# A change to a kernel

A Trainium2 kernel in Tile for eight cores. Each change is traced through the code before it is run; then its result is given, and at the end why.

## The inputs

From the reference program:

~~~python
D_MODEL = 2048
BATCH = 1
SEQ = 256
DEPTH = 1
CHUNK = 64
EPS = 1e-6
M_WIDTH = D_MODEL // 2
M_HEADS = 4
M_HEAD_DIM = M_WIDTH // M_HEADS
CONV_WIDTH = 4
S_WIDTH = D_MODEL // 4
S_GROUP = 16
S_GROUPS = S_WIDTH // S_GROUP
S_STATE = 64
STEP_MIN = 1e-3
STEP_MAX = 1e-1
N_BRANCH = 2
IN_COLS = 2 * M_WIDTH + S_WIDTH + N_BRANCH * D_MODEL
FFN_HIDDEN = ((-(-8 * D_MODEL // 3) + 255) // 256) * 256
kernel_name = 'hybrid_mlstm_s5_gated_block'
_first_inputs = setup_float32
_narrow_inputs = setup_float32
~~~

The reference program's inputs, by name, type and shape, before any split over the cores:

~~~text
x: bfloat16 [1, 256, 2048]
norm_mix_g: bfloat16 [1, 2048]
w_in: bfloat16 [1, 2048, 6656]
conv_w: bfloat16 [1, 4, 1024]
conv_b: bfloat16 [1, 1024]
w_q: bfloat16 [1, 4, 256, 256]
w_k: bfloat16 [1, 4, 256, 256]
w_v: bfloat16 [1, 4, 256, 256]
w_if: bfloat16 [1, 3072, 8]
b_if: bfloat16 [1, 8]
mh_norm_g: bfloat16 [1, 1024]
skip: bfloat16 [1, 1024]
w_up_m: bfloat16 [1, 1024, 2048]
s5_a_re: bfloat16 [1, 32, 64]
s5_a_im: bfloat16 [1, 32, 64]
s5_log_step: bfloat16 [1, 32]
s5_b_re: bfloat16 [1, 32, 64, 16]
s5_b_im: bfloat16 [1, 32, 64, 16]
s5_c_re: bfloat16 [1, 32, 16, 64]
s5_c_im: bfloat16 [1, 32, 16, 64]
s5_d: bfloat16 [1, 512]
w_glu: bfloat16 [1, 512, 512]
b_glu: bfloat16 [1, 512]
w_up_s: bfloat16 [1, 512, 2048]
b_gate: bfloat16 [1, 4096]
w_out: bfloat16 [1, 2048, 2048]
norm_ffn_g: bfloat16 [1, 2048]
w_ffn_gate: bfloat16 [1, 2048, 5632]
w_ffn_up: bfloat16 [1, 2048, 5632]
w_ffn_down: bfloat16 [1, 5632, 2048]
norm_final_g: bfloat16 [2048]
~~~

## The kernel

This version passes the check below. Parts that the changes do not touch are left out, as marked.

~~~python
import math
import numpy as np
import ml_dtypes
import concourse.bass as bass
from concourse import mybir
from concourse.libnrt import PhysicalAddress, logical_to_physical_core_id
from concourse.replica_groups import get_dma_mask_from_physical
BF = mybir.dt.bfloat16
F32 = mybir.dt.float32
AF = mybir.ActivationFunctionType
OP = mybir.AluOpType
ALL8 = ("core_a", "core_b", "hbm")
HEAD = ("core_a", "core_b")
EPS = 1e-6
MAGIC = 12582912.0
def input_shard_spec():
    return {
        "conv_w": (None, None, HEAD),
        "conv_b": (None, HEAD),
        "w_q": (None, HEAD, None, None),
        "w_k": (None, HEAD, None, None),
        "w_v": (None, HEAD, None, None),
        "mh_norm_g": (None, ALL8),
        "skip": (None, ALL8),
        "w_up_m": (None, None, ALL8),
        "w_up_s": (None, None, ALL8),
        "s5_a_re": (None, ALL8, None),
        "s5_a_im": (None, ALL8, None),
        "s5_log_step": (None, ALL8),
        "s5_b_re": (None, ALL8, None, None),
        "s5_b_im": (None, ALL8, None, None),
        "s5_c_re": (None, ALL8, None, None),
        "s5_c_im": (None, ALL8, None, None),
        "s5_d": (None, ALL8),
        "w_out": (None, None, ALL8),
        "norm_ffn_g": (None, ALL8),
        "w_ffn_gate": (None, None, ALL8),
        "w_ffn_up": (None, None, ALL8),
        "w_ffn_down": (None, ALL8, None),
    }
def _consts():
    p = np.arange(128)
    r, q = p // 16, p % 16
    maskc = np.zeros((128, 2, 2, 64))
    for j in range(2):
        for i in range(2):
            g = 2 * j + i
            maskc[64 * i:64 * i + 64, 0, j, 16 * g:16 * g + 16] = 1
            maskc[64 * i:64 * i + 64, 1, j, 16 * g:16 * g + 16] = -1
    cb = np.concatenate([np.eye(128), maskc.reshape(128, 256)], axis=1)
    sel2 = (p[:, None] // 8 == p[None, :] // 8).astype(np.float64)
    cf = np.stack([p, 7 + 8 * q, 8 * q + r], axis=1)
    pc = np.zeros((8, 128, 2))
    for c in range(8):
        for s in range(8):
            for o in (0, 64):
                pc[c, o + s * 8 + c // 2, 0] = 1
                pc[c, o + s * 8 + 4 + c // 2, 1] = 1
    f = np.float32
    return cb.astype(ml_dtypes.bfloat16), cf.astype(f), sel2.astype(f), pc.astype(f)
def kernel(tc, ins, outs):
    nc = tc.nc
    out = outs[0]
    V, S, G, T, SP = nc.vector, nc.scalar, nc.gpsimd, nc.tensor, nc.sync
# ... lines 65 to 68 left out
    dpc = nc.inline_tensor(npc, name="pc_tab")
    pid = SP.partition_id()
    par = pid % 2
    hd = pid // 2
    SYNC = mybir.DependencyInfo(mybir.DependencyClass.Sync, mybir.DependencyReason.DATA)
    with (
        tc.sbuf_pool(name="sb", bufs=1) as pool,
        tc.sbuf_pool(name="ra", bufs=1) as pra,
        tc.sbuf_pool(name="rb", bufs=1) as prb_,
        tc.sbuf_pool(name="rc", bufs=1) as prc,
        tc.sbuf_pool(name="tmp", bufs=2) as tmp,
        tc.psum_pool(name="ps", bufs=8) as psp,
    ):
        places = {
            "xs": (pra, 0), "wx": (pra, 8), "xT": (pra, 16), "wg0": (pra, 24), "wg1": (pra, 32), "wop": (pra, 40), "wu": (pra, 44),
            "bu": (pra, 0), "y1": (pra, 2), "y2": (pra, 4), "zz": (pra, 6),
            "lf": (pra, 8), "Fc": (pra, 9), "av": (pra, 10), "Mx": (pra, 11), "e2": (pra, 12), "zt": (pra, 13), "om": (pra, 14), "skx": (pra, 15),
            "wfd0": (pra, 0), "wfd1": (pra, 4), "wfd2": (pra, 8), "wfd3": (pra, 12), "wfd4": (pra, 16), "wfd5": (pra, 20),
            "wf1": (pra, 24),
            "jk0": (prb_, 12), "jk1": (prb_, 14), "jk2": (prb_, 16), "jk3": (prb_, 18), "jk4": (prb_, 4), "jk5": (prb_, 6),
            "wglu": (prb_, 0), "wum": (prb_, 8), "wout": (prb_, 12),
            "hT": (prb_, 12), "db0": (prb_, 0), "db1": (prb_, 2), "db2": (prb_, 4), "db3": (prb_, 6), "gfx": (prb_, 8), "db4": (prb_, 7), "jkf0": (prb_, 10), "jkf1": (prb_, 10), "zg0": (prb_, 16), "zg1": (prb_, 18),
            "ph": (prc, 0), "gt0": (prc, 0), "gt1": (prc, 2), "scm": (prb_, 4), "z1": (prb_, 4), "qa": (prb_, 6), "sky": (prb_, 7), "rd": (prc, 2),
        }
        def sb(shape, dt, name):
            if name in places:
                p, o = places[name]
                return p.tile(shape, dt, name=name, tag=name, offset=o * 1024)
            return pool.tile(shape, dt, name=name)
        def tp(shape, dt, tag):
            return tmp.tile(shape, dt, name=tag, tag=tag)
        cnt = [0]
        def ps(shape, dt=F32):
            cnt[0] += 1
            return psp.tile(shape, dt, name="ps%d" % cnt[0], tag="b")
        def ld(out, in_, eng=None, after=None):
            d = (eng or SP).dma_start(out=out, in_=in_)
            if after is not None:
                tc.add_manual_dep(d.ins, after.ins.name, SYNC, reason="order of loads")
            return d
        with tc.manual_schedule():
            rG = sb([64, 2, 256], BF, "rG")
            rS = sb([64, 8, 256], BF, "rS")
            rM = sb([128, 8, 256], BF, "rM")
            rMg = [sb([128, 8, 2, 128], BF, "rMg%d" % t) for t in range(2)]
            rX = sb([128, 2, 8, 2, 128], BF, "rX")
            rQ = sb([8, 2, 256], BF, "rQ")
            rR = sb([128, 2, 256], BF, "rR")
            dparts = ((0, (0, 1)), (0, (2, 3)), (1, (0, 1)), (1, (2,)), (1, (3,)))
            rD = [sb([128, len(f), 512], BF, "rD%d" % j) for j, (_, f) in enumerate(dparts)]
            rE = sb([128, 8, 256], BF, "rE")
            rO = [sb([128, 8, 256], BF, "rO%d" % j) for j in range(2)]
            xs = sb([128, 2, 2048], BF, "xs")
            xv = ins["x"][0].rearrange("(tt p) d -> p tt d", p=128)
# ... lines 123 to 134 left out
            W = ins["w_in"][0].rearrange("(p k) c -> p k c", k=16)
# ... lines 136 to 158 left out
            for i in range(2):
                ld(wx[:, 8 * i:8 * i + 8, :], W[:, 8 * i:8 * i + 8, bass.ds(pid * 128, 128)])
            ld(wu[:], W[:, :, bass.ds(2048 + pid * 64, 64)])
            ld(cb[:, 128:384], dcb[:, 128:384])
            wq = sb([128, 2, 256], BF, "wq")
# ... lines 164 to 167 left out
            WIF = ins["w_if"][0]
            ld(wif[:, 0:2, :], WIF[bass.ds(hd * 256, 256), :].rearrange("(c p) g -> p c g", p=128))
            ld(wif[:, 2:4, :], WIF[bass.ds(hd * 256 + 1024, 256), :].rearrange("(c p) g -> p c g", p=128))
            ld(wif[:, 4, :], WIF[bass.ds(pid * 128 + 2048, 128), :])
            ld(bifr[:], ins["b_if"][0].rearrange("(g o) -> g o", o=1))
            ld(wop[:, 0:8, :], W[:, 0:8, bass.ds(1024 + pid * 128, 128)])
            ld(wk[:], ins["w_k"][0, 0].rearrange("(c p) e -> p c e", p=128))
            wvv = ins["w_v"][0, 0].rearrange("(c p) e -> p c e", p=128)
            ld(wv[:, :, 0:128], wvv[:, :, bass.ds(par * 128, 128)])
            ld(wv[:, :, 128:256], wvv[:, :, bass.ds(128 - par * 128, 128)])
            bgv = ins["b_gate"][0].rearrange("(b d) -> b d", b=2)
            for b in range(2):
                ld(prB[2 + 2 * b:4 + 2 * b, :], bgv[b, bass.ds(pid * 256, 256)].rearrange("(c p) -> c p", p=128))
            wglu = sb([128, 4, 512], BF, "wglu")
            wum = sb([128, 8, 256], BF, "wum")
            wus = sb([128, 4, 256], BF, "wus")
            xo = sb([128, 2, 256], BF, "xo")
            ident = cb[:, 0:128]
            maskc = cb[:, 128:384].rearrange("p (s j c) -> p s j c", s=2, j=2)
            negI = sb([128, 128], BF, "negI")
            ones = sb([128, 128], BF, "ones")
            mask = sb([128, 384], BF, "mask")
            wide = sb([128, 256], BF, "wide")
            selres = sb([128, 128], BF, "selres")
            iota = sb([128, 256], F32, "iota")
            sel2 = sb([128, 128], F32, "sel2")
            cc_cm = tc.collective(replica_groups=[list(range(8))],
                                  shared_outs=[t[:] for t in (rG, rS, rM, *rMg, rX, rQ, rR, *rD, rE, *rO)], sems=20)
            with cc_cm as cc:
                sems = iter(cc.sems)
                def exch(dst, src, dst_tile, **kw):
                    sem = next(sems)
                    inc = cc.remote_dma_broadcast_einops(dst, src, remote_sem=sem, **kw)
                    cc.wait_inc(sem, inc, acquire=[dst_tile[:]])
                epst = sb([128, 1], F32, "epst")
                hpi = sb([128, 1], F32, "hpi")
                zero = sb([128, 1], F32, "zero")
                onec = sb([128, 1], F32, "onec")
                lne = sb([128, 1], F32, "lne")
                forty = sb([128, 1], F32, "forty")
                tiny = sb([128, 1], F32, "tiny")
                wz = sb([128, 512], BF, "wz")
                xm = sb([128, 2, 260], BF, "xm")
                V.memset(wz[:], 0.0)
                pair = (V.partition_id() // 2) * 2
                pidG = G.partition_id()
                parG = pidG % 2
                for t, v in ((epst, EPS), (hpi, math.pi / 2), (zero, 0.0), (onec, 1.0), (lne, math.log(EPS)), (forty, 40.0), (tiny, 1e-18)):
                    V.memset(t[:], v)
                V.memset(xm[:, :, 0:4], 0.0)
                V.memset(ones[:], 1.0)
                V.tensor_tensor_scan(out=iota[:], data0=onec[:].to_broadcast([128, 256]), data1=onec[:].to_broadcast([128, 256]), initial=-1.0,
                                     op0=OP.mult, op1=OP.add)
                def warm(n):
                    pw_ = ps([128, 512])
                    for _ in range(n):
                        T.matmul(pw_[:, 0:256], lhsT=wz[:, 0:128], rhs=wz[:, 0:256], start=True, stop=True)
# ... lines 225 to 247 left out
                def sumsq(eng, tt, slot, o, n):
                    jk = sb([128, 1024], BF, "jk%d" % jkn[0])
                    jkn[0] += 1
                    xa = xs[:, tt, o:o + n]
                    if eng is S:
                        S.activation(jk[:, 0:n], xa, AF.Square, accum_out=ss[:, tt, slot:slot + 1])
                    else:
                        V.scalar_tensor_tensor(out=jk[:, 0:n], in0=xa, scalar=1.0, in1=xa, op0=OP.mult, op1=OP.mult, accum_out=ss[:, tt, slot:slot + 1])
                def radd(tt):
                    V.tensor_reduce(out=sst[:, tt:tt + 1], in_=ss[:, tt, :], axis=mybir.AxisListType.X, op=OP.add)
                def rnorm(tt):
                    S.activation(r1[:, tt:tt + 1], sst[:, tt:tt + 1], AF.Ln, scale=1.0 / 2048, bias=epst[:])
                    S.activation(r1[:, tt:tt + 1], r1[:, tt:tt + 1], AF.Exp, scale=-0.5)
                def mkdg(tt):
                    V.tensor_scalar(out=dg[:, tt, :], in0=ident, scalar1=r1[:, tt:tt + 1], scalar2=None, op0=OP.mult)
                xsv = xs[:].rearrange("p tt (q k) -> p tt k q", k=16)
                ptb = {}
                def xpose(tt, b):
                    pt = ps([128, 4, 128])
                    for kk in range(4):
                        T.matmul(pt[:, kk, :], lhsT=xsv[:, tt, 4 * b + kk, :], rhs=dg[:, tt, :], start=True, stop=True)
                    ptb[tt, b] = pt
                def evac_dve(tt, b):
                    V.tensor_tensor(out=xT[:, 4 * b:4 * b + 4, tt * 128:tt * 128 + 128], in0=ptb[tt, b][:],
                                    in1=gmf[:, 4 * b:4 * b + 4].unsqueeze(2).to_broadcast([128, 4, 128]), op=OP.mult)
                def evac_act(tt, b):
                    for kk in range(4):
                        k = 4 * b + kk
                        S.activation(xT[:, k, tt * 128:tt * 128 + 128], ptb[tt, b][:, kk, :], AF.Copy, scale=gmf[:, k:k + 1])
# ... lines 277 to 329 left out
                V.tensor_scalar(out=selres[:], in0=iota[:, 0:128], scalar1=cf[:, 2:3], scalar2=None, op0=OP.is_equal)
                toks = [slice(0, 128), slice(128, 256)]
                def proj(dst, w, c0, cn, ks=range(16), tok=slice(0, 256)):
                    for k in ks:
                        T.matmul(dst, lhsT=w[:, k, c0:c0 + cn], rhs=xT[:, k, tok], start=(k == 0), stop=(k == 15))
                pxm = ps([128, 256])
                proj(pxm[:], wx, 0, 128)
                xmo = sb([128, 256], BF, "xmo")
                i_xmo = S.activation(xmo[:], pxm[:], AF.Copy)
                exch(rE[:], xmo[:], rE, repeat="R p f -> S p R f")
                ld(wop[:, 8:16, :], W[:, 8:16, bass.ds(1024 + pid * 128, 128)], after=i_xmo)
                ld(prB[0:1, :], ins["mh_norm_g"][:, :])
# ... lines 342 to 346 left out
                def load_gate(b, k0, k1, after=None):
                    return ld(wg[b][:, k0:k1, :], W[:, k0:k1, bass.ds(2560 + b * 2048 + pid * 256, 256)], after=after)
                load_gate(1, 0, 8)
                load_gate(1, 8, 16)
# ... lines 351 to 382 left out
                for ri in range(2):
                    V.tensor_tensor(out=bb[:, :, ri, :], in0=sB[:, ri, :, :], in1=cfrb, op=OP.mult)
                    V.tensor_tensor(out=u1[:, :, ri, :], in0=sB[:, 1 - ri, :, :], in1=cfib, op=OP.mult)
                V.tensor_copy(xm[:, :, 4:260], rE[:, bass.ds(pair, 2), :])
                V.tensor_tensor(out=bb[:, :, 0, :], in0=bb[:, :, 0, :], in1=u1[:, :, 0, :], op=OP.subtract)
                V.tensor_tensor(out=bb[:, :, 1, :], in0=bb[:, :, 1, :], in1=u1[:, :, 1, :], op=OP.add)
                Z = sb([128, 2, 2, 64], BF, "Z")
                sC2 = sb([64, 2, 2, 64], BF, "sC2")
                G.tensor_copy(sC2[:], sC[:].unsqueeze(2).to_broadcast([64, 2, 2, 64]))
                G.tensor_copy(xo[:], xs[:, :, bass.ds(pidG * 256, 256)])
                pcg = sb([64, 256], BF, "pcg")
                for i in range(2):
# ... lines 395 to 407 left out
                BT = sb([64, 2, 2, 128], BF, "BT")
# ... lines 409 to 413 left out
                CT = sb([128, 3, 2, 64], BF, "CT")
# ... lines 415 to 442 left out
                def drive(j):
                    pbs[j] = ps([128, 2, 256])
                    for ri in range(2):
                        T.matmul(pbs[j][:, ri, :], lhsT=BT[:, j, ri, :], rhs=uT[:], start=True, stop=True)
                    S.activation(bu[:, j, :, :], pbs[j][:], AF.Copy)
                drive(0)
                pg = ps([8, 256])
                for i, s in enumerate((qT[:, 0, :], qT[:, 1, :], kT[:, 0, :], kT[:, 1, :])):
                    T.matmul(pg[:], lhsT=wifs[:, i, :], rhs=s, start=(i == 0), stop=False)
                T.matmul(pg[:], lhsT=wif[:, 4, :], rhs=vT[:], start=False, stop=True)
                gp = sb([8, 2, 256], BF, "gp")
                S.activation(gp[:, 0, :], pg[:], AF.Identity, bias=bif8[:])
# ... lines 455 to 461 left out
                i_gp = V.scalar_tensor_tensor(out=gp[:, 1, :], in0=pg[:], scalar=bif8[:], in1=gp[:, 0, :], op0=OP.add, op1=OP.subtract)
                exch(rG[:].rearrange_multi_partition("(r g) i t -> r g i t", g=8), gp[:], rG, repeat="R g i t -> S R g i t")
                V.tensor_tensor(out=y2[:, 0, :, :], in0=bu[:, 0, :, :], in1=snb[0], op=OP.mult)
                load_gate(0, 0, 8, after=i_gp)
                load_gate(0, 8, 16)
                ld(wus[:], ins["w_up_s"][0].rearrange("(r p) c -> p r c", p=128))
                ld(wglu[:], ins["w_glu"][0].rearrange("(r p) c -> p r c", p=128))
                ld(wum[:], ins["w_up_m"][0].rearrange("(r p) c -> p r c", p=128))
                wout = sb([128, 8, 2, 256], BF, "wout")
                WO = ins["w_out"][0].rearrange("(r j p) c -> p r j c", j=2, p=128)
                ld(wout[:, :, 0, :], WO[:, :, 0, :])
                pB = ps([128, 12], BF)
                T.transpose(pB[:], prB[:], ident[0:12, 0:12])
                pcB = sb([128, 12], F32, "pcB")
                pcH = sb([128, 12], F32, "pcH")
                S.activation(pcB[:], pB[:], AF.Copy)
                G.tensor_scalar(out=pcH[:], in0=pcB[:], scalar1=0.5, scalar2=None, op0=OP.mult)
                s5f = sb([64, 1], F32, "s5f")
                G.tensor_copy(s5f[:], s5d[:])
                proj(po[:], wop, 0, 128, range(8, 14))
                to = sb([128, 256], F32, "to")
                V.tensor_tensor(out=y1[:, 1, :, :], in0=bu[:, 1, :, :], in1=csb[1], op=OP.mult)
                V.tensor_tensor(out=y2[:, 1, :, :], in0=bu[:, 1, :, :], in1=snb[1], op=OP.mult)
                pzr = [None, None]
                def zrot(j):
                    pr_ = ps([128, 2, 256])
                    T.matmul(pr_[:, 0, :], lhsT=ident, rhs=y1[:, j, 0, :], start=True, stop=False)
                    T.matmul(pr_[:, 0, :], lhsT=ident, rhs=y2[:, j, 1, :], start=False, stop=True)
                    T.matmul(pr_[:, 1, :], lhsT=ident, rhs=y1[:, j, 1, :], start=True, stop=False)
                    T.matmul(pr_[:, 1, :], lhsT=negI[:], rhs=y2[:, j, 0, :], start=False, stop=True)
                    pzr[j] = pr_
                zrot(0)
                pif = [None, None]
                def gsum(i):
                    pif[i] = ps([128, 256])
                    for part in range(2):
                        T.matmul(pif[i][:], lhsT=pcg[:, 128 * i:128 * i + 128], rhs=rG[:, part, :], start=(part == 0), stop=(part == 1))
                gsum(1)
                lf = sb([128, 256], F32, "lf")
# ... lines 501 to 524 left out
                def scan(j, ri):
                    mb = mag[:, j:j + 1].to_broadcast([128, 256])
                    V.tensor_tensor_scan(out=zz[:, j, ri, :], data0=mb, data1=pzr[j][:, ri, :], initial=0.0, op0=OP.mult, op1=OP.add)
# ... lines 528 to 558 left out
                py = ps([64, 256])
                T.matmul(py[:], lhsT=CT[:, 0, 0, :], rhs=y1[:, 0, 0, :], start=True, stop=False)
                T.matmul(py[:], lhsT=CT[:, 2, 0, :], rhs=y2[:, 0, 0, :], start=False, stop=False)
                T.matmul(py[:], lhsT=CT[:, 0, 1, :], rhs=y1[:, 1, 0, :], start=False, stop=False)
                T.matmul(py[:], lhsT=CT[:, 2, 1, :], rhs=y1[:, 1, 1, :], start=False, stop=False)
                T.matmul(py[:], lhsT=CT[:, 1, 1, :], rhs=y2[:, 1, 1, :], start=False, stop=False)
                T.matmul(py[:], lhsT=CT[:, 2, 1, :], rhs=y2[:, 1, 0, :], start=False, stop=True)
                V.tensor_tensor(out=scm[:], in0=psc[:], in1=mask[:], op=OP.mult)
                dd0 = sb([128, 384], F32, "dd0")
                S.activation(dd0[:, 0:256], Mx[:], AF.Exp, scale=-1.0, bias=ac[:, 0:1])
                S.activation(dd0[:, 256:384], Mx[:, 128:256], AF.Exp, scale=-1.0, bias=ac[:, 1:2])
                e2 = sb([128, 256], F32, "e2")
                G.tensor_tensor(out=e2[:], in0=Fc[:], in1=Mx[:], op=OP.add)
                gt = [sb([128, 2, 256], F32, "gt%d" % b) for b in range(2)]
                def gate(b, c):
                    S.activation(gt[b][:, c, :], (pg0, pg1)[b][c][:], AF.Tanh, scale=0.5, bias=pcH[:, 2 + 2 * b + c:3 + 2 * b + c])
                ys = sb([64, 256], F32, "ys")
                yw = sb([64, 256], F32, "yw")
                gs = sb([64, 256], BF, "gs")
                sc = sb([128, 384], BF, "sc")
                G.tensor_scalar(out=skx[:], in0=xc[:, bass.ds(parG, 1), :].rearrange("p o t -> p (o t)"), scalar1=pcB[:, 1:2], scalar2=None, op0=OP.mult)
                G.tensor_tensor(out=skx[:], in0=to[:], in1=skx[:], op=OP.mult)
                G.memset(rO[1][:], 0.0)
                S.activation(e2[:], e2[:], AF.Exp, scale=-2.0, bias=lne[:])
                V.scalar_tensor_tensor(out=sc[:], in0=dd0[:], scalar=1.0, in1=scm[:], op0=OP.min, op1=OP.mult)
                V.scalar_tensor_tensor(out=ys[:], in0=uT[:], scalar=s5f[:], in1=py[:], op0=OP.mult, op1=OP.add)
                S.activation(yw[:], ys[:], AF.Square, scale=math.sqrt(0.044715))
                V.scalar_tensor_tensor(out=yw[:], in0=yw[:], scalar=1.0, in1=ys[:], op0=OP.add, op1=OP.mult)
                V.tensor_scalar(out=yw[:], in0=yw[:], scalar1=-26.0, scalar2=None, op0=OP.max)
                proj(pg0[0][:], wg[0], 0, 128, range(7, 12))
                pn = [ps([128, 256]) for _ in range(2)]
                pd = ps([128, 256])
                for dst, l0, l1 in ((pn[1], vs[:, 0, 128:256], vs[:, 1, 128:256]), (pn[0], vs[:, 0, 0:128], vs[:, 1, 0:128]), (pd, ones[:], ones[:])):
                    T.matmul(dst[:], lhsT=l0, rhs=sc[:, 0:256], start=True, stop=False)
                    T.matmul(dst[:, 128:256], lhsT=l1, rhs=sc[:, 256:384], start=False, stop=True)
                sq = sb([128, 2, 256], BF, "sq")
                zt = sb([128, 256], F32, "zt")
# ... lines 596 to 613 left out
                S.preload_act_table_set("silu_and_others")
                exch(rS[:], gs[:], rS, repeat="R p f -> S p R f")
                om = sb([128, 256], F32, "om")
                omb = sb([128, 256], BF, "omb")
                V.scalar_tensor_tensor(out=om[:], in0=qa[:], scalar=pcB[:, 0:1], in1=zt[:], op0=OP.mult, op1=OP.mult)
                i_om = V.tensor_tensor(out=omb[:], in0=om[:], in1=skx[:], op=OP.add)
                exch(rM[:], omb[:], rM, repeat="R p f -> S p R f")
                gate(1, 0)
                gate(0, 0)
# ... lines 623 to 625 left out
                for r in (0, 2):
                    V.tensor_copy(yr[0:64, r:r + 2, :], rS[:, 2 * r:2 * r + 4:2, :])
                    V.tensor_copy(yr[64:128, r:r + 2, :], rS[:, 2 * r + 1:2 * r + 4:2, :])
                pxo = ps([128, 2, 256], BF)
                for c in range(2):
# ... lines 631 to 640 left out
                WG = ins["w_ffn_gate"][0].rearrange("(r j p) c -> p r j c", j=2, p=128)
                WU = ins["w_ffn_up"][0].rearrange("(r j p) c -> p r j c", j=2, p=128)
                wf = [None, None]
                def load_f(j, i, g, after=None):
                    if wf[j] is None:
                        wf[j] = sb([128, 8, 1408], BF, "wf%d" % j)
                    ld(wf[j][:, 2 * i:2 * i + 2, 704 * g:704 * g + 704], (WU if g else WG)[:, 2 * i:2 * i + 2, j, :], after=after)
                ld(wout[:, :, 1, :], WO[:, :, 1, :], after=i_om)
                load_f(0, 0, 0)
# ... lines 650 to 657 left out
                i_mg = None
                for t, tok in enumerate(toks):
                    if t == 1:
                        proj(pgh[1][:], wg[0], 128, 128, range(4, 16), tok)
                    S.activation(gt[0][:, 1, tok], pgh[t][:], AF.Tanh, scale=0.5, bias=pcH[:, 3:4])
                    mg = sb([128, 2, 128], BF, "mg%d" % t)
                    pym = [ps([128, 128]) for _ in range(2)]
# ... lines 665 to 667 left out
                    for c in range(2):
                        for r in range(8):
                            T.matmul(pym[c][:], lhsT=wum[:, r, c * 128:c * 128 + 128], rhs=rM[:, r, tok], start=(r == 0), stop=(r == 7))
                    for c in range(2):
                        for r in range(4):
                            T.matmul(pys[c][:], lhsT=wus[:, r, c * 128:c * 128 + 128], rhs=yg[:, r, tok], start=(r == 0), stop=(r == 3))
                    for g, m, p in ((0, m0, pym), (1, m1, pys)):
                        for c in range(2):
                            V.scalar_tensor_tensor(out=m[:, c, :], in0=gt[g][:, c, tok], scalar=1.0, in1=p[c][:], op0=OP.add, op1=OP.mult)
                    i_mg = V.scalar_tensor_tensor(out=mg[:], in0=m1[:], scalar=0.5, in1=m0[:], op0=OP.mult, op1=OP.add)
                    exch(rMg[t][:], mg[:], rMg[t], repeat="R p c f -> S p R c f")
                load_f(0, 1, 0, after=i_mg)
                warm(8)
# ... lines 681 to 683 left out
                i_xgs = []
                for t, tok in enumerate(toks):
                    xg = sb([128, 2, 128], BF, "xg%d" % t)
                    px = [ps([128, 128]) for _ in range(2)]
                    for c in range(2):
                        for j in range(2):
                            for r in range(8):
                                T.matmul(px[c][:], lhsT=wout[:, r, j, c * 128:c * 128 + 128], rhs=rMg[t][:, r, j, :],
                                         start=(j == 0 and r == 0), stop=(j == 1 and r == 7))
                        i_xg = V.scalar_tensor_tensor(out=xg[:, c, :], in0=px[c][:], scalar=pcH[:, 6 + c:7 + c], in1=xog[:, c, tok], op0=OP.mult, op1=OP.add)
                    i_xgs.append(i_xg)
                    sem = next(sems)
                    inc = cc.remote_dma_broadcast_einops(rX[:, t], xg[:], remote_sem=sem, repeat="R p c f -> S p R c f")
                    cc.wait_inc(sem, inc, acquire=[rX[:, t]])
                    for c in range(2):
                        i_x1 = V.scalar_tensor_tensor(out=x1[:, c, tok], in0=px[c][:], scalar=0.5, in1=xoT[:, c, tok], op0=OP.mult, op1=OP.add)
                    S.activation(x1q[:, :, tok], x1[:, :, tok], AF.Square)
                pf = [ps([128, 2, 256]) for _ in range(5)] + [ps([128, 256])]
                r2 = sb([128, 256], F32, "r2")
                def ffn_mm(i, j, rs=range(8), t=None):
                    tok = slice(0, 256) if t is None else toks[t]
                    for gu, o in ((None, 640),) if i == 5 else ((0, i * 128), (1, 768 + i * 128)):
                        dst = pf[5][:, tok] if i == 5 else pf[i][:, gu, tok]
                        for r in rs:
                            rhs = rX[:, :, r, j, :] if t is None else rX[:, t, r, j, :]
                            T.matmul(dst, lhsT=wf[j][:, r, o:o + 128], rhs=rhs, start=(j == 0 and r == 0 and gu != 1 and t == 0),
                                     stop=(j == 1 and r == 7 and gu != 0))
# ... lines 711 to 732 left out
                V.tensor_tensor(out=q1[:, 1, :], in0=pq2[0:1, :], in1=q1[:, 0, :], op=OP.subtract)
                exch(rQ[:].rearrange_multi_partition("(r o) i t -> r o i t", o=1), q1[:], rQ, repeat="R o i t -> S R o i t")
                xr = sb([128, 2, 256], BF, "xr")
                i_xr = V.tensor_copy(xr[:], pxr[:])
                exch(rR[:].rearrange_multi_partition("(r q) tt f -> r q tt f", q=16), xr[:], rR,
                     rearrange="R (S q) tt f -> S R q tt f")
                load_f(1, 1, 1, after=i_xr)
                for i in (2, 3):
                    load_f(1, i, 0)
                    load_f(1, i, 1)
                WD = ins["w_ffn_down"][0]
                wfd = []
                for i in range(6):
                    n = 128 if i < 5 else 64
                    t = sb([128, 2048], BF, "wfd%d" % i)
                    ld(t[0:n, :], WD[i * 128:i * 128 + n, :])
                    if i == 5:
                        ld(t[64:128, :], WD[576:640, :])
                    wfd.append(t)
                ld(sel2[:], ds2[:])
                gf = sb([128, 256], BF, "gf")
                gfv = ins["norm_final_g"][:].rearrange("(f c) -> f c", f=8)
                for q in range(16):
                    ld(gf[8 * q:8 * q + 8, :], gfv)
                for rr in range(2, 4):
                    for i in (5, 0, 1, 2, 3, 4):
                        ffn_mm(i, 0, (2 * rr, 2 * rr + 1))
                pr2 = ps([128, 256])
                for i in range(2):
                    T.matmul(pr2[:], lhsT=ones[0:8, :], rhs=rQ[:, i, :], start=(i == 0), stop=(i == 1))
                S.activation(r2[:], pr2[:], AF.Ln, scale=1.0 / 2048, bias=epst[:])
                S.activation(r2[:], r2[:], AF.Exp, scale=-0.5)
                S.preload_act_table_set("silu_and_others")
                hT = sb([128, 6, 256], BF, "hT")
                G.memset(hT[64:128, 5, :], 0.0)
                ga = sb([128, 6, 256], BF, "ga")
                ub = sb([128, 6, 256], BF, "ub")
                for rr in range(4):
                    for i in (5, 0, 1):
                        ffn_mm(i, 1, (2 * rr, 2 * rr + 1))
                for i in (5, 0, 1, 2, 3, 4):
                    if i in (2, 3, 4):
                        ffn_mm(i, 1)
                    n = 128 if i < 5 else 64
                    gr = tp([128, 256], F32, "gr")
                    if i == 5:
                        V.tensor_tensor(out=ub[0:64, 0, :], in0=pf[5][64:128, :], in1=r2[64:128, :], op=OP.mult)
                        V.tensor_tensor(out=gr[0:64, :], in0=pf[5][0:64, :], in1=r2[0:64, :], op=OP.mult)
                    else:
                        V.tensor_tensor(out=gr[:], in0=pf[i][:, 0, :], in1=r2[:], op=OP.mult)
                        V.tensor_tensor(out=ub[64:128, i, :], in0=pf[i][0:64, 1, :], in1=r2[0:64, :], op=OP.mult)
                        V.tensor_tensor(out=ub[0:64, i + 1, :], in0=pf[i][64:128, 1, :], in1=r2[64:128, :], op=OP.mult)
                    S.activation(ga[0:n, i, :], gr[0:n, :], AF.Silu)
                    if i < 5:
                        V.tensor_tensor(out=hT[:, i, :], in0=ga[:, i, :], in1=ub[:, i, :], op=OP.mult)
                    if i == 4:
                        V.tensor_tensor(out=hT[0:64, 5, :], in0=ga[0:64, 5, :], in1=ub[0:64, 5, :], op=OP.mult)
                S.preload_act_table_set("natural_log_exp_and_others")
                ov = out[0].rearrange("(tt r q) (e f) -> tt q e r f", tt=2, r=8, e=8)
                pz2, s3, zg, r3, sqs = {}, {}, {}, {}, {}
                cols = [slice(256 * h, 256 * h + 256) for h in range(2)]
                dbs, pds = {}, {}
                def down_mm(part, k, js=range(6)):
                    tt, fcs = dparts[part]
                    if part not in dbs:
                        dbs[part] = sb([128, len(fcs), 512], BF, "db%d" % part)
                    if (part, k) not in pds:
                        pds[part, k] = [ps([128, 256]) for _ in range(2)] if part == 4 else [ps([128, 512])]
                    w = 512 // len(pds[part, k])
                    for h, pdn in enumerate(pds[part, k]):
                        for i in js:
                            o = fcs[k] * 512 + h * w
                            T.matmul(pdn[:], lhsT=hT[:, i, tt * 128:tt * 128 + 128], rhs=wfd[i][:, o:o + w], start=(i == 0), stop=(i == 5))
                def down_out(part, k):
                    db, pd_ = dbs[part], pds[part, k]
                    if part == 4:
                        S.activation(db[:, k, cols[0]], pd_[0][:], AF.Copy)
                        r = V.tensor_copy(db[:, k, cols[1]], pd_[1][:])
                    elif k == 0:
                        r = V.tensor_copy(db[:, k, :], pd_[0][:])
                    else:
                        r = S.activation(db[:, k, :], pd_[0][:], AF.Copy)
                    if k == len(dparts[part][1]) - 1:
                        exch(rD[part][:].rearrange_multi_partition("(r q) k f -> r q k f", q=16), db[:], rD[part],
                             rearrange="R (S q) k f -> S R q k f")
                    return r
                def gather(tt, fcs):
                    if tt not in pz2:
                        pz2[tt] = ps([128, 256])
                        T.matmul(pz2[tt][:], lhsT=selres[:], rhs=rR[:, tt, :], start=True, stop=False)
                    for part, (t, fs) in enumerate(dparts):
                        for k, fc in enumerate(fs):
                            if t == tt and fc in fcs:
                                for h in range(2):
                                    e = 2 * fc + h
                                    T.matmul(pz2[tt][:], lhsT=wide[:, 7 - e:135 - e], rhs=rD[part][:, k, cols[h]], start=False, stop=(e == 7))
                def stats(tt):
                    s3[tt] = sb([128, 1], F32, "s3%d" % tt)
                    jkf = sb([128, 256], F32, "jkf%d" % tt)
                    zg[tt] = sb([128, 256], F32, "zg%d" % tt)
                    S.activation(jkf[:], pz2[tt][:], AF.Square, accum_out=s3[tt][:])
                    V.tensor_tensor(out=zg[tt][:], in0=pz2[tt][:], in1=gf[:], op=OP.mult)
                def scale(tt):
                    ps3 = ps([128, 1])
                    T.matmul(ps3[:], lhsT=sel2[:], rhs=s3[tt][:], start=True, stop=True)
                    r3[tt] = sb([128, 1], F32, "r3%d" % tt)
                    S.activation(r3[tt][:], ps3[:], AF.Ln, scale=1.0 / 2048, bias=epst[:])
                    S.activation(r3[tt][:], r3[tt][:], AF.Exp, scale=-0.5)
                ob = [sb([128, 256], BF, "ob%d" % j) for j in range(2)]
                def emit(tt):
                    V.tensor_scalar(out=ob[tt][:], in0=zg[tt][:], scalar1=r3[tt][:], scalar2=None, op0=OP.mult)
                def store(eng, tt, j):
                    return eng.dma_start(out=ov[tt].rearrange("q e r f -> (q e) r f")[64 * j:64 * j + 64], in_=rO[tt][64 * j:64 * j + 64, :, :])
                for js in (range(4), range(4, 6)):
                    for k in range(2):
                        down_mm(0, k, js)
                for k in range(2):
                    down_out(0, k)
                for k in range(2):
                    down_mm(1, k)
                    down_out(1, k)
                down_mm(2, 0)
                down_out(2, 0)
                gather(0, (0, 1))
                down_mm(2, 1)
                down_out(2, 1)
                gather(0, (2, 3))
                stats(0)
                down_mm(3, 0, range(4))
                scale(0)
                down_mm(3, 0, range(4, 6))
                emit(0)
                exch(rO[0][:], ob[0][:], rO[0], repeat="R p f -> S p R f")
                down_out(3, 0)
                down_mm(4, 0)
                i_db = down_out(4, 0)
                for j in range(2):
                    st = store(SP, 0, j)
                    tc.add_manual_dep(st.ins, i_db.ins.name, SYNC, reason="order of stores")
                gather(1, (0, 1, 2, 3))
                stats(1)
                scale(1)
                emit(1)
                rsem = [next(sems) for _ in range(4)]
                quarters = [slice(32 * j, 32 * j + 32) for j in range(4)]
                for arm in tc.SwitchCoreId([mybir.EngineType.Pool], n=512):
                    first = arm.logical - arm.logical % 8
                    to_phys = logical_to_physical_core_id(first, arm.node_id_4)
                    pa = PhysicalAddress.from_phys(to_phys, node_id=arm.node_id_4)
                    for j in range(4):
                        cc.remote_dma(rO[1][quarters[j], arm.logical % 8, :], ob[1][quarters[j], :], remote_sem=rsem[j], pid=pa.pnc, routing_id=pa.rid,
                                      dma_engine_mask=get_dma_mask_from_physical(arm.pa.phys, to_phys))
                    if arm.logical == first:
                        total = sum(get_dma_mask_from_physical(logical_to_physical_core_id(first + r, arm.node_id_4), to_phys).bit_count() for r in range(8))
                        for j in range(4):
                            cc.wait_inc(rsem[j], total, acquire=[rO[1][quarters[j], :, :]])
                for j in range(4):
                    dst = ov[1].rearrange("q e r f -> (q e) r f")[quarters[j]]
                    (SP if j % 2 == 0 else S).dma_start(out=dst, in_=rO[1][quarters[j], :, :])
~~~

## The check

Each version is built for the chip and then run in the instruction-level simulator with its race detector on. The run must end, and the outputs must be finite and agree with the reference within bounds. A version can fail by a data race, a semaphore race, a deadlock, NaN or inf, wrong values, a read of memory that it has not written, or a refusal by the build. The simulator fills memory that was never written with NaN and refuses most reads of bytes that still belong to an earlier tile. Tile gives a tile its slot at its first write; tiles of one tag take their slots in the order in which the code first writes them, while other ready work may be reordered; a deadlock over slots is found when the kernel is built.

## Change 1, to the kernel above

~~~diff
--- before.py
+++ after.py
@@ -36,7 +36,6 @@
         "norm_ffn_g": (None, ALL8),
         "w_ffn_gate": (None, None, ALL8),
         "w_ffn_up": (None, None, ALL8),
-        "w_ffn_down": (None, ALL8, None),
     }
 def _consts():
     p = np.arange(128)
@@ -83,7 +82,7 @@
             "xs": (pra, 0), "wx": (pra, 8), "xT": (pra, 16), "wg0": (pra, 24), "wg1": (pra, 32), "wop": (pra, 40), "wu": (pra, 44),
             "bu": (pra, 0), "y1": (pra, 2), "y2": (pra, 4), "zz": (pra, 6),
             "lf": (pra, 8), "Fc": (pra, 9), "av": (pra, 10), "Mx": (pra, 11), "e2": (pra, 12), "zt": (pra, 13), "om": (pra, 14), "skx": (pra, 15),
-            "wfd0": (pra, 0), "wfd1": (pra, 4), "wfd2": (pra, 8), "wfd3": (pra, 12), "wfd4": (pra, 16), "wfd5": (pra, 20),
+            "wfd0": (pra, 0), "wfd1": (pra, 4), "wfd2": (pra, 8), "wfd3": (pra, 12), "wfd4": (pra, 16), "wfd5": (pra, 20), "wfd6": (pra, 22),
             "wf1": (pra, 24),
             "jk0": (prb_, 12), "jk1": (prb_, 14), "jk2": (prb_, 16), "jk3": (prb_, 18), "jk4": (prb_, 4), "jk5": (prb_, 6),
             "wglu": (prb_, 0), "wum": (prb_, 8), "wout": (prb_, 12),
@@ -192,7 +191,7 @@
             iota = sb([128, 256], F32, "iota")
             sel2 = sb([128, 128], F32, "sel2")
             cc_cm = tc.collective(replica_groups=[list(range(8))],
-                                  shared_outs=[t[:] for t in (rG, rS, rM, *rMg, rX, rQ, rR, *rD, rE, *rO)], sems=20)
+                                  shared_outs=[t[:] for t in (rG, rS, rM, *rMg, rX, rQ, rR, *rD, rE, *rO)], sems=21)
             with cc_cm as cc:
                 sems = iter(cc.sems)
                 def exch(dst, src, dst_tile, **kw):
@@ -209,7 +208,10 @@
                 wz = sb([128, 512], BF, "wz")
                 xm = sb([128, 2, 260], BF, "xm")
                 V.memset(wz[:], 0.0)
-                pair = (V.partition_id() // 2) * 2
+                pidV = V.partition_id()
+                pair = (pidV // 2) * 2
+                mate = pair + (1 - pidV % 2)
+                parT = T.partition_id() % 2
                 pidG = G.partition_id()
                 parG = pidG % 2
                 for t, v in ((epst, EPS), (hpi, math.pi / 2), (zero, 0.0), (onec, 1.0), (lne, math.log(EPS)), (forty, 40.0), (tiny, 1e-18)):
@@ -742,13 +744,14 @@
                     load_f(1, i, 1)
                 WD = ins["w_ffn_down"][0]
                 wfd = []
-                for i in range(6):
-                    n = 128 if i < 5 else 64
-                    t = sb([128, 2048], BF, "wfd%d" % i)
-                    ld(t[0:n, :], WD[i * 128:i * 128 + n, :])
-                    if i == 5:
-                        ld(t[64:128, :], WD[576:640, :])
-                    wfd.append(t)
+                for i in range(5):
+                    wfd.append(sb([128, 2048], BF, "wfd%d" % i))
+                    ld(wfd[i][:], WD[bass.ds(pid * 704 + i * 128, 128), :])
+                wfd5 = sb([128, 4, 256], BF, "wfd5")
+                wfd6 = sb([64, 512], BF, "wfd6")
+                for o, pp in ((0, pid), (64, hd * 2 + (1 - par))):
+                    ld(wfd5[o:o + 64, :, :], WD[bass.ds(pp * 704 + 640, 64), :].rearrange("p (f b) -> p f b", f=4)[:, :, bass.ds(par * 256, 256)])
+                ld(wfd6[:], WD[bass.ds(pid * 704 + 640, 64), 1536:2048])
                 ld(sel2[:], ds2[:])
                 gf = sb([128, 256], BF, "gf")
                 gfv = ins["norm_final_g"][:].rearrange("(f c) -> f c", f=8)
@@ -764,7 +767,6 @@
                 S.activation(r2[:], r2[:], AF.Exp, scale=-0.5)
                 S.preload_act_table_set("silu_and_others")
                 hT = sb([128, 6, 256], BF, "hT")
-                G.memset(hT[64:128, 5, :], 0.0)
                 ga = sb([128, 6, 256], BF, "ga")
                 ub = sb([128, 6, 256], BF, "ub")
                 for rr in range(4):
@@ -779,21 +781,27 @@
                         V.tensor_tensor(out=ub[0:64, 0, :], in0=pf[5][64:128, :], in1=r2[64:128, :], op=OP.mult)
                         V.tensor_tensor(out=gr[0:64, :], in0=pf[5][0:64, :], in1=r2[0:64, :], op=OP.mult)
                     else:
+                        if i == 4:
+                            V.tensor_tensor(out=ub[0:64, 5, :], in0=pf[4][64:128, 1, :], in1=r2[64:128, :], op=OP.mult)
+                            V.tensor_tensor(out=hT[0:64, 5, :], in0=ga[0:64, 5, :], in1=ub[0:64, 5, :], op=OP.mult)
+                            exch(rS[:], hT[0:64, 5, :], rS, repeat="R p f -> S p R f")
                         V.tensor_tensor(out=gr[:], in0=pf[i][:, 0, :], in1=r2[:], op=OP.mult)
                         V.tensor_tensor(out=ub[64:128, i, :], in0=pf[i][0:64, 1, :], in1=r2[0:64, :], op=OP.mult)
-                        V.tensor_tensor(out=ub[0:64, i + 1, :], in0=pf[i][64:128, 1, :], in1=r2[64:128, :], op=OP.mult)
+                        if i < 4:
+                            V.tensor_tensor(out=ub[0:64, i + 1, :], in0=pf[i][64:128, 1, :], in1=r2[64:128, :], op=OP.mult)
                     S.activation(ga[0:n, i, :], gr[0:n, :], AF.Silu)
                     if i < 5:
                         V.tensor_tensor(out=hT[:, i, :], in0=ga[:, i, :], in1=ub[:, i, :], op=OP.mult)
-                    if i == 4:
-                        V.tensor_tensor(out=hT[0:64, 5, :], in0=ga[0:64, 5, :], in1=ub[0:64, 5, :], op=OP.mult)
+                V.tensor_copy(hT[64:128, 5, :], rS[:, bass.ds(mate, 1), :].rearrange("p o f -> p (o f)"))
                 S.preload_act_table_set("natural_log_exp_and_others")
                 ov = out[0].rearrange("(tt r q) (e f) -> tt q e r f", tt=2, r=8, e=8)
                 pz2, s3, zg, r3, sqs = {}, {}, {}, {}, {}
                 cols = [slice(256 * h, 256 * h + 256) for h in range(2)]
                 dbs, pds = {}, {}
-                def down_mm(part, k, js=range(6)):
+                def down_mm(part, k, js=(0, 1, 2, 3, 5, 4)):
                     tt, fcs = dparts[part]
+                    tok = slice(tt * 128, tt * 128 + 128)
+                    fc = fcs[k]
                     if part not in dbs:
                         dbs[part] = sb([128, len(fcs), 512], BF, "db%d" % part)
                     if (part, k) not in pds:
@@ -801,8 +809,13 @@
                     w = 512 // len(pds[part, k])
                     for h, pdn in enumerate(pds[part, k]):
                         for i in js:
-                            o = fcs[k] * 512 + h * w
-                            T.matmul(pdn[:], lhsT=hT[:, i, tt * 128:tt * 128 + 128], rhs=wfd[i][:, o:o + w], start=(i == 0), stop=(i == 5))
+                            if i < 5:
+                                o = fc * 512 + h * w
+                                T.matmul(pdn[:], lhsT=hT[:, i, tok], rhs=wfd[i][:, o:o + w], start=(i == 0), stop=(i == 4))
+                            elif part == 4:
+                                T.matmul(pdn[:], lhsT=hT[0:64, 5, tok], rhs=wfd6[:, h * w:h * w + w], start=False, stop=False)
+                            else:
+                                T.matmul(pdn[:, bass.ds(parT * 256, 256)], lhsT=hT[:, 5, tok], rhs=wfd5[:, fc, :], start=False, stop=False)
                 def down_out(part, k):
                     db, pd_ = dbs[part], pds[part, k]
                     if part == 4:
@@ -843,14 +856,13 @@
                     V.tensor_scalar(out=ob[tt][:], in0=zg[tt][:], scalar1=r3[tt][:], scalar2=None, op0=OP.mult)
                 def store(eng, tt, j):
                     return eng.dma_start(out=ov[tt].rearrange("q e r f -> (q e) r f")[64 * j:64 * j + 64], in_=rO[tt][64 * j:64 * j + 64, :, :])
-                for js in (range(4), range(4, 6)):
+                for part in range(2):
                     for k in range(2):
-                        down_mm(0, k, js)
-                for k in range(2):
-                    down_out(0, k)
-                for k in range(2):
-                    down_mm(1, k)
-                    down_out(1, k)
+                        down_mm(part, k, (0, 1, 2, 3))
+                for part in range(2):
+                    for k in range(2):
+                        down_mm(part, k, (5, 4))
+                        down_out(part, k)
                 down_mm(2, 0)
                 down_out(2, 0)
                 gather(0, (0, 1))
@@ -858,9 +870,9 @@
                 down_out(2, 1)
                 gather(0, (2, 3))
                 stats(0)
-                down_mm(3, 0, range(4))
+                down_mm(3, 0, (0, 1, 2, 3))
                 scale(0)
-                down_mm(3, 0, range(4, 6))
+                down_mm(3, 0, (5, 4))
                 emit(0)
                 exch(rO[0][:], ob[0][:], rO[0], repeat="R p f -> S p R f")
                 down_out(3, 0)
~~~

### Trace

1. The diff, hunk by hunk.
 - `input_shard_spec` loses `w_ffn_down`, so `ins["w_ffn_down"][0]` becomes the full [5632, 2048].
 - `places` gains `wfd6` at 22 KiB of `pra`.
 - `sems` goes from 20 to 21.
 - New values: `pidV`, `mate` (VectorE) and `parT` (TensorE).
 - The down-weight loads become five full tiles, `wfd5` [128,4,256] and `wfd6` [64,512], with rows picked by `pid`.
 - The Pool memset of `hT[64:128, 5, :]` goes.
 - In trip i == 4, `ub[0:64,5]` and `hT[0:64,5]` are computed early and broadcast into `rS` a second time. A copy then fills `hT[64:128,5]` from `rS[mate]`.
 - `down_mm`: new order of chunks, a half-width write at `parT * 256`, and `wfd6` for part 4.
 - The driver of parts 0, 1 and 3 is reordered.

2. Row arithmetic. FFN_HIDDEN is (5462 + 255)//256·256 = 5632, which over 8 cores is 704 = 5·128 + 64. Core 0 reads rows 0–639 into `wfd0..4`, and its tail is 640–703. Core 7 starts at 4928; trip i = 4 reads 5440–5567, and the tail is 5568–5631, the last row. `hd * 2 + (1 - par)` gives 1 for pid 0, 0 for pid 1 and 6 for pid 7, so every access stays within 5632. `w_in` is also absent from the spec and is indexed by `pid`, so an absent entry means the whole tensor.

3. Are the load shapes equal? `"p (f b) -> p f b", f=4` gives b = 512; the `ds(par*256,256)` slice leaves [64,4,256], which is `wfd5[o:o+64]`. `wfd6` takes 64 rows by columns 1536:2048, 512 columns. The expression form `1 - par` matches `128 - par * 128` in the kernel, and rearranging after a `ds` slice occurs in the `WIF` load. A second `ds` on a rearranged operand only adds to its offset; no printed line shows two together.

4. Space. `wfd5` takes 4·256·2 = 2048 bytes, 20–22 KiB. `wfd6` takes 1024 bytes, 22–23 KiB. `wf1` begins at 24 KiB. The old `wfd5` covered 20–24 KiB, so no new older tile is overlapped; `xT` (16–24 KiB) has finished before the FFN.

5. Do the semaphores suffice? The exchanges are rE, rG, rS, rM (4), rMg (2), rX (2), rQ, rR (2), rD (5), rO[0] (1) and `rsem` (4): 20. The new exchange makes 21, which is the new argument. It takes its own semaphore, so no increment can meet another wait.

6. Can a fast core overwrite `rS` on a slow core B before B's `yr` copies have read it? B's copies are VectorE instructions ahead of B's `mg`. The Trainium skill's PSUM page calls the VectorE queue strict FIFO, and `mg` also depends on `yg` through `pys`. B's broadcast of `mg` follows that. The sender's `px` matmuls read `rMg[t][:, r, j, :]` for all r, hence wait on B; `xg`, `rX`, `ffn_mm`, `pf[4]` and `hT[0:64,5]` come after. Every second send is therefore after every first read. The path from `yr` to `yg` is left out, but VectorE order alone carries this. The same chain orders the two remote writes, because B waited for the first semaphore before reading.

7. Source of the broadcast. `hT[0:64,5]` needs `ga[0:64,5]`, made on trip i = 5, the first trip, and `ub[0:64,5]` from `pf[4][64:128,1]`. `ffn_mm(4, 1)` stands at the top of trip i = 4, before that read. Rows: `pf[4][:,1]` holds up columns 64+512 = 576–703, so its upper half is 640–703; `pf[5][0:64]` holds gate columns 640–703. These match. The multiply has one PSUM input, which is legal. The later write of `hT[64:128,5]` touches other partitions than the send reads.

8. The removed memset. Who writes `hT[64:128,5]` now? `V.tensor_copy(hT[64:128, 5, :], rS[:, bass.ds(mate, 1), :]...)`, before any `down_mm`. `mate` is 1 for pid 0, 0 for pid 1 and 7 for pid 6. Slots of `rS` go by sender rank, as the `yr` copies use them. Source and destination are 64 partitions each. The first write of `hT` is now chunk 0's multiply, after `wout`'s reads by `px`, so the region's reuse is still ordered through data.

9. Deadlock? Every core sends before its VectorE reaches the copy that waits, and the send depends only on earlier VectorE work. TensorE meanwhile has chunks 0–3, which need `hT` 0–3. No core waits for something behind its own wait.

10. PSUM slots. Six `pf` tiles and two free slots stand before the down phase. Four `[128,512]` tiles are now opened before any `down_out`, so two `pf` tiles must be released first. Their VectorE reads depend only on `ffn_mm`, already ahead on TensorE, and on `r2`. Nothing there waits for a down matmul. Later tiles follow the four `down_out` calls, which need only chunks 5 and 4, reachable after step 9.

11. Accumulation. For part 0, k = 0: i = 0 starts over 512 columns, 1–3 add, 5 adds to 256 columns at `parT*256`, and 4 stops over 512. By the Trainium skill's PSUM page, a matmul without the first flag adds where the bit is set; i = 0 set it for all 512 columns, so the half-width add is sound. Split calls keep i = 0 in the first list and 4 in the last; the default order also begins with 0 and ends with 4. The start is TensorE's and the write stays within one 2 KiB bank.

12. Is the sum right? An even core adds own and mate tails for columns 0–255 of each fc; its mate adds both for 256–511. After `gather` sums all cores, each tail counts once per column. Part 4 is fc 3 with two 256-column tiles: `hT[0:64,5]` against `wfd6[:, h*256:...]`, own tail on all 512 columns, also once. Contraction sizes agree: 128 with 128, 64 with 64. Part 3 is fc 2 and takes the paired route.

13. Operand legality of `pdn[:, bass.ds(parT * 256, 256)]`: a register-held offset on a matmul output, fp32 at byte 0 or 1024, with partitions fixed. `parT` comes from TensorE's own `partition_id`, so the register belongs to the engine that uses it. Readers in `down_out` follow the i = 4 matmul over the full tile, which is later in TensorE order.

14. Weighing. No printed line yields a fault. The riskiest access is the second remote write into `rS`; it closes because `px` reads every core's `rMg`, sent after that core's `yr` copies. The remaining doubt lies in the builder's handling of the dynamic matmul output and the doubly dynamic load. The forecast is a pass.

Verdict before the run: it passes the check (chance of passing: 80 in 100).

### Result

The version failed with a data race.

~~~text
concourse.bass_interp.WorkerRaceCondition: Worker process crashed during simulation: 1 (exit code 1)
Worker 1 raised bass_rust.RaceCondition: Multi-core race on rO1_131: prior op issued by core 0, current op issued by core 3 (detected on core 0)
WRITE(rO1_131) without proper synchronization with prior op WRITE(rO1_131) which is core 0 Pool instruction #39, but this WRITE is only synchronized with core 0 Pool instructions through #38.
Prior Instruction I-687 :  PL Memset out=[dt.bfloat16@rO1_131_set:[[2048, 128], [1, 2048]]] mode=Const constant=0  update:S[Pool_88]++1 layer=timed_kernel
Current Instruction I-1527 :  PL RemoteDMAHostgenTriggerAnt wait:S[monotonic_255]>=R[Pool_monotonic_255_cnt] out=[dt.bfloat16@rO1_131_set+768:[[2048, 32], [1, 256]]] in=[dt.bfloat16@ob1_1360_set:[[256, 32], [1, 256]]] local_sem_update=SyncUpdate(sync_type='semaphore', id=144, ant_name='DMAHOSTGEN2_88', update_mode='sem-add-imm', update_value=16, update_reg=None) dma_engine_masks=[65535] alu_ops=[0] n_srcs=[1] n_dsts=[1] dst_core_ids=[4] dst_routing_ids=[0] dst_write_sems=[118] dst_write_sem_names=['collective_17_88'] src_core_ids=[256] src_read_sems=[256] src_read_sem_names=['']  layer=timed_k [cut]
Prior Instruction Traceback:
File "kernel.py", line 583, in kernel
G.memset(rO[1][:], 0.0)
Current Instruction Traceback:
File "kernel.py", line 895, in kernel
cc.remote_dma(rO[1][quarters[j], arm.logical % 8, :], ob[1][quarters[j], :], remote_sem=rsem[j], pid=pa.pnc, routing_id=pa.rid,
~~~

## Trying a fix

The message sets core 0's Pool instruction #39, `G.memset(rO[1][:], 0.0)`, against core 3's `cc.remote_dma` into slot 3 of `rO[1]` on core 0 (offset 768 = 3 * 256); that write is ordered only behind Pool #38, likely the `skx` multiply just ahead. `omb` reads `skx`, and core 3 waits for `omb` through `rM`. Nothing reads core 0's `rO[1]` memset before the send. Formerly `G.memset(hT[64:128, 5, :], 0.0)` stood later on Pool, and the down matmuls waited for it, which covered #39. Change 1 deleted that line. A repair that keeps the memset must put its completion on the path to every peer. Placing it before the two `skx` instructions does so through `omb` and `rM`, without restoring a dead write of `hT`. No other printed shared buffer is filled locally. The message is cut at its layer name.

~~~diff
--- before.py
+++ after.py
@@ -579,7 +579,7 @@
                 gs = sb([64, 256], BF, "gs")
                 sc = sb([128, 384], BF, "sc")
+                G.memset(rO[1][:], 0.0)
                 G.tensor_scalar(out=skx[:], in0=xc[:, bass.ds(parG, 1), :].rearrange("p o t -> p (o t)"), scalar1=pcB[:, 1:2], scalar2=None, op0=OP.mult)
                 G.tensor_tensor(out=skx[:], in0=to[:], in1=skx[:], op=OP.mult)
-                G.memset(rO[1][:], 0.0)
                 S.activation(e2[:], e2[:], AF.Exp, scale=-2.0, bias=lne[:])
                 V.scalar_tensor_tensor(out=sc[:], in0=dd0[:], scalar=1.0, in1=scm[:], op0=OP.min, op1=OP.mult)
~~~

VectorE's wait for `skx` before `omb` now counts Pool past the memset. Each peer needs this core's `rM` before its `mg`, and hence before `ob[1]`, so all four quarter sends are ordered. No instruction, byte or semaphore is added, and `rO[1]` shares its place with no printed tile. What remains is a second fault hidden behind this race, in the tail arithmetic or the last stores; most of the kernel had already run. Chance of passing: 90 in 100.

The patched version passed the check.

The pass confirms that the memset was the unordered write, and that its completion reaches every peer once `skx` waits behind it; the patched version was not run on a chip. It cures the fault: `omb` now waits past the memset before `rM` is sent. The `skx` instructions now queue behind the memset.

## Why change 1 failed

The rule, as the message applies it, is that a remote write must be ordered after the owner's earlier write of the same bytes. Before the change the wait on the `hT` memset left core 0 through `rD`, which each peer gathers before `emit(1)`. The moved memset is a cure because each Q7 core takes its queue in order and all these operands span 128 partitions, so completion of `skx` by all eight cores implies that of the memset.

On a chip only the checker objects: the memset is queued directly behind `skx`, while the peer's write follows the whole FFN and core 0's own `rD` sends. That margin is time, not a wait, and was not run.

The trace in hindsight. Step 8 went wrong. It asked "The removed memset. Who writes `hT[64:128,5]` now?" and found the new writer, but never listed the waits that the removed Pool instruction gave. It assumed that a memset only supplies bytes.

The printed code showed the loss: after `G.memset(rO[1][:], 0.0)`, the `hT` memset was the only printed Pool compute instruction whose result another engine consumed. No step visited the closing `cc.remote_dma` of `rO[1]` as a second writer of memset bytes.

Step 14's "No printed line yields a fault" is therefore false. It picked the second write into `rS` as the riskiest access, and the pass of the patched version, which keeps that write, reports nothing there. Step 5's count of 21 semaphores holds.

To carry over. When an engine's instruction is removed or moved to another engine, find which earlier instructions of its old engine were ordered for other engines or cores only by waits on it. Check above all a memset of a buffer that a peer later writes remotely.
